# A change to a kernel

A Trainium2 kernel in Tile. Each change is traced through the code before it is run; then its result is given, and at the end why.

## The inputs

From the reference program:

~~~python
D_MODEL = 1024
BATCH = 1
SEQ = 256
DEPTH = 1
PLE_DIM = 256
GMLP_WIDTH = 1024
GMLP_GROUPS = 8
GMLP_CHUNK = 128
MOBA_HEADS = 8
MOBA_HEAD_DIM = 128
MOBA_WIDTH = MOBA_HEADS * MOBA_HEAD_DIM
MOBA_BLOCK = 256
MOBA_TOPK = 3
MOBA_QCHUNK = 32
REL_BUCKETS = 32
REL_MAX_DISTANCE = 1024
PEER_HEADS = 8
PEER_N_KEYS = 128
PEER_N_EXPERTS = PEER_N_KEYS * PEER_N_KEYS
PEER_TOPK = 16
PEER_KEY_DIM = 256
PEER_KEY_HALF = PEER_KEY_DIM // 2
PEER_TOK_CHUNK = 128
IN_WIDTHS = (GMLP_WIDTH, GMLP_WIDTH, MOBA_WIDTH, MOBA_WIDTH, MOBA_WIDTH, D_MODEL, D_MODEL)
IN_TOTAL = sum(IN_WIDTHS)
LN_EPS = 1e-5
NEG_INF = -1e30
_first_inputs = first_inputs
_narrow_inputs = first_inputs
DEPTH_2 = 2
N_MIXERS = 3
HEAD_DIM = 64
N_HEADS = D_MODEL // HEAD_DIM
D_FF = 4 * D_MODEL
ROPE_THETA = 10000.0
NORM_EPS = 1e-6
NEG_INF_2 = -1e30
NSA_KV_GROUPS = 4
NSA_CMP_LEN = 32
NSA_CMP_STRIDE = 16
NSA_CMP_HIDDEN = 4 * HEAD_DIM
NSA_SEL_LEN = 64
NSA_TOP_N = 16
NSA_WINDOW = 512
NSA_SEL_QBLOCK = 32
def setup_inputs(seed=0):
    out = dict(first_inputs(seed))
    for name, value in second_inputs(seed + 1).items():
        if name != "x":
            out[name + "_2"] = value
    for name, value in third_inputs(seed + 2).items():
        if name != "x":
            out[name + "_3"] = value
    return out
def setup_inputs(seed=0):
    import zlib
    import numpy as np
    out = dict(_drawn_inputs(seed))
    spreads = {}
    factors = {'norm_g_2': 8.0,
     'nsa_cmp_pos_2': 6.475,
     'fox_b_f_2': 3.433,
     'c_3': 3.462,
     'ada_w_3': 3.309,
     'ada_b_3': 8.0,
     'norm1_w_3': 8.0,
     'norm2_w_3': 8.0,
     'final_norm_w_3': 7.536,
     'm_w_in_3': 7.485,
     'm_i_bias_3': 24.396,
     'm_f_bias_3': 8.0,
     'm_conv_w_3': 8.0,
     'm_conv_b_3': 64.0,
     'm_norm_w_3': 8.0,
     'm_w_out_3': 7.55,
     'h_w_in_3': 6.355,
     'h_norm_w_3': 64.0,
     'h_w_out_3': 6.298,
     'ffn_w_gate_3': 6.019,
     'ffn_w_up_3': 5.619,
     'ffn_w_down_3': 5.657,
     'moe_router_3': 8.0,
     'moe_w_gate_3': 8.0,
     'moe_w_up_3': 7.524,
     'moe_w_down_3': 7.494}
    for name, (base, spread) in spreads.items():
        noise = np.random.default_rng([zlib.crc32(name.encode()), seed]).standard_normal(out[name].shape)
        drawn = base * np.exp(spread * noise) if base else spread * noise
        out[name] = jnp.asarray(drawn.astype(out[name].dtype))
    for name, factor in factors.items():
        out[name] = (out[name] * factor).astype(out[name].dtype)
    return out
~~~

## The kernel

This version passes the check below. Parts that the changes do not touch are left out, as marked.

~~~python
import math
from contextlib import ExitStack, contextmanager
from itertools import chain
import numpy as np
import concourse.bacc as bacc
import concourse.bass as bass
import concourse.tile as tile
from concourse import mybir
from concourse.bass_utils import run_bass_kernel_spmd
F32 = mybir.dt.float32
F32R = mybir.dt.float32r
I32 = mybir.dt.int32
U32 = mybir.dt.uint32
AF = mybir.ActivationFunctionType
OP = mybir.AluOpType
# ... lines 16 to 18 left out
T = 256
# ... lines 20 to 25 left out
GELS = 21
WHOLE = 20
ADDS = 4
LNV = 8
EPS = (1e-6, 1e-5)
BASE = ("warm", "rs_v", "rs_r", "rs_t", "sqk", "yk", "sq2", "icol")
# ... lines 32 to 37 left out
class Pack:
    def __init__(self):
        self.parts, self.at, self.n = [], {}, 0
# ... lines 41 to 45 left out
        self.at[name] = (self.n, a.shape[1])
# ... lines 47 to 183 left out
class Core:
    def __init__(self, tc, ctx, dram, vec_at):
        self.tc, self.nc, self.d = tc, tc.nc, dram
        nc = self.nc
        pool = lambda name, bufs, **k: ctx.enter_context(tc.tile_pool(name=name, bufs=bufs, **k))
        self.keep = pool("keep", 1)
        self.wp = pool("weights", 2)
        self.hn = pool("hn", 2)
        self.base = self.sm = pool("small", 2)
        self.pmm = pool("pmm", 2, space=PSUM)
        self.pac = pool("pac", 4, space=PSUM)
        self.pms = pool("pms", 2, space=PSUM)
        self.dr = pool("scratch", 1, space=DRAM)
        self.n = self.wide = 0
        self.kept = {}
        self.cst = self.keep.tile([128, CONST.n], F32, name="cst")
        nv = dram["vec"].shape[1]
        self.vecs = self.keep.tile([128, nv], F32, name="vecs")
        self.vec_at = vec_at
# ... lines 203 to 214 left out
    def big(self, shape=None, dt=F32, nm="a"):
# ... lines 216 to 218 left out
            t = self.sm.tile([128, WCH], dt, tag="wide", bufs=self.wide, name=self.name(nm))
        if shape is None:
# ... lines 221 to 229 left out
    def phase(self, name, wide, kept=()):
        before = self.wide, self.sm, self.kept
        self.wide = wide
        self.kept = {**self.kept, **{t: self.sm for t in kept}}
        with self.tc.tile_pool(name=name, bufs=2) as self.sm:
            yield
        self.wide, self.sm, self.kept = before
    def small(self, shape, dt=F32, tag="s", bufs=2):
        pool = self.base if tag in BASE else self.kept.get(tag, self.sm)
        return pool.tile([128] + list(shape), dt, tag=tag, bufs=bufs, name=self.name(tag))
# ... lines 240 to 276 left out
    def lin_chunk(self, src, x, kts=KT, apart=False):
# ... lines 278 to 280 left out
        if apart:
# ... lines 282 to 298 left out
    def add_sum(self, ps, col, x, first, last, ones="onesD", square=True):
        nc = self.nc
        n = x.shape[-1] // 128
        if square:
            sq = self.small([n * 128], tag="sqk", bufs=2)
            nc.scalar.activation(sq, x, AF.Square)
            x = sq
        for i in range(n):
            nc.tensor.matmul(ps[:, col + i:col + i + 1], x[:, i * 128:i * 128 + 128], self.C(ones)[:, :1],
                             start=first and i == 0, stop=last, skip_group_check=True)
# ... lines 309 to 311 left out
        v, r, t = (self.small([n], tag=g) for g in ("rs_v", "rs_r", "rs_t"))
        nc.scalar.activation(t, var, AF.Sqrt, bias=self.C(eps))
        nc.vector.tensor_scalar(v, var, eps, -0.5, op0=OP.add, op1=OP.mult)
        nc.vector.reciprocal(r, t)
        nc.vector.tensor_tensor(t, r, r, op=OP.mult)
        nc.vector.tensor_tensor(t, t, v, op=OP.mult)
        nc.vector.scalar_tensor_tensor(r, t, 1.5, r, op0=OP.add, op1=OP.mult)
        return r
    def warm_sqrt(self, x):
        self.nc.scalar.activation(self.small([1], tag="warm"), x, AF.Sqrt)
    def spread(self, ps, r):
        for i in range(r.shape[-1]):
            self.nc.tensor.matmul(ps[:, i * 128:i * 128 + 128], r[:, i:i + 1].to_broadcast([128, 128]),
                                  self.C("ident"), start=True, stop=True)
        return ps
    def rows_add(self, ps, x, first, last):
        self.nc.tensor.matmul(ps, self.C("onesD"), x, start=first, stop=last)
    def rstd_rows(self, sums, eps):
        return self.spread(self.ms_ps()[:, :T], self.rstd(sums[:, :2], eps))
    def squares(self, x):
        s = Squares(self)
        for j in range(4):
            s.add(x[:, 2 * j:2 * j + 2])
        return s
    def rms(self, x, sums, g, b=None, eps=1e-6):
        nc = self.nc
        r = self.rstd_rows(self.fold(sums), eps)
        hi, lo = self.big([KT, T], F32R, nm="nhi"), self.big([KT, T], F32R, nm="nlo")
        for k in range(KT):
            y = self.small([T], tag="yk", bufs=3)
            nc.vector.scalar_tensor_tensor(y, x[:, k], g[:, k:k + 1], r, op0=OP.mult, op1=OP.mult)
            if b is None:
                self.split(y, hi[:, k], lo[:, k])
            else:
                nc.scalar.activation(hi[:, k], y, AF.Identity, bias=b[:, k:k + 1])
                nc.vector.scalar_tensor_tensor(lo[:, k], y, b[:, k:k + 1], hi[:, k], op0=OP.add, op1=OP.subtract)
        return hi, lo
    def rms_whole(self, x, sums, g, b=None, eps=1e-6, out=None):
        nc = self.nc
        r = self.rstd_rows(self.fold(sums), eps)
        for k in range(KT):
            nc.vector.scalar_tensor_tensor(out[:, k], x[:, k], g[:, k:k + 1], r, op0=OP.mult, op1=OP.mult)
            if b is not None:
                nc.scalar.activation(out[:, k], out[:, k], AF.Identity, bias=b[:, k:k + 1])
        return out
    def layer_norm(self, r, mean, g, b, g_next=None):
        nc = self.nc
        sq = Squares(self, nc.vector)
        for k in range(KT):
            nc.vector.tensor_tensor(r[:, k], r[:, k], mean, op=OP.subtract)
            if k % 2:
                sq.add(r[:, k - 1:k + 1])
        gh, bh = g, b
        if g_next is not None:
            gh, bh = (self.small([KT], tag=t, bufs=1) for t in ("gh", "bh"))
            nc.gpsimd.tensor_tensor(gh, g, g_next, op=OP.mult)
            nc.gpsimd.tensor_tensor(bh, b, g_next, op=OP.mult)
        rs = self.rstd_rows(self.fold(sq), 1e-5)
        hi, lo = (self.big([KT, T], F32R, nm="lhi"), self.big([KT, T], F32R, nm="llo"))
        sq = Squares(self)
        for k in range(KT):
            y = self.small([T], tag="yk", bufs=3)
            c = slice(k, k + 1)
            nc.vector.tensor_tensor(y, r[:, k], rs, op=OP.mult)
            nc.scalar.activation(hi[:, k], y, AF.Identity, scale=gh[:, c], bias=bh[:, c])
            eng = nc.vector if k < LNV else nc.gpsimd
            eng.tensor_scalar(r[:, k], y, g[:, c], b[:, c], op0=OP.mult, op1=OP.add)
            if g_next is None:
                nc.vector.tensor_tensor(lo[:, k], r[:, k], hi[:, k], op=OP.subtract)
            else:
                nc.vector.scalar_tensor_tensor(lo[:, k], r[:, k], g_next[:, c], hi[:, k], op0=OP.mult, op1=OP.subtract)
                if k % 2:
                    sq.add(r[:, k - 1:k + 1])
        return sq, (hi, lo)
    def transpose(self, out, in_):
        self.nc.tensor.transpose(out, in_, self.C("ident"))
    def add_normed(self, x, src, gm, sq, g=None):
        nc = self.nc
        r = self.rstd_rows(self.fold(sq), 1e-6)
        rs = self.small([T], tag="rsb", bufs=1)
        nc.scalar.activation(rs, r, AF.Copy)
        nxt = Squares(self, None if g is not None else nc.vector)
        parts = (self.big([KT, T], F32R, nm="nhi"), self.big([KT, T], F32R, nm="nlo")) if g is not None else None
        for k in range(KT):
            m = self.small([T], tag="yk", bufs=3)
            nc.vector.scalar_tensor_tensor(m, src(k), gm[:, k:k + 1], rs, op0=OP.mult, op1=OP.mult)
            eng = nc.vector if k < ADDS else nc.gpsimd
            eng.tensor_tensor(x[:, k], x[:, k], m, op=OP.add)
            if g is not None:
                self.scaled(x, k, g, parts)
            if k % 2:
                nxt.add(x[:, k - 1:k + 1])
        return nxt, parts
    def scaled(self, x, k, g, parts):
        hi, lo = parts[0][:, k], parts[1][:, k]
        self.nc.scalar.activation(hi, x[:, k], AF.Copy, scale=g[:, k:k + 1])
        self.nc.vector.scalar_tensor_tensor(lo, x[:, k], g[:, k:k + 1], hi, op0=OP.mult, op1=OP.subtract)
    def fold(self, sq):
        ps = self.sums()
        n = len(sq.tiles)
        for i, t in enumerate(sq.tiles):
            for f in range(2):
                self.add_sum(ps, 0, t[:, f], i + f == 0, i == n - 1 and f == 1, square=False)
        return ps
    def inverse(self, sums, eps=1e-6):
        r = self.rstd(sums[:, :2], eps)
        col, row = self.small([2], tag="icol", bufs=1), self.small([T], tag="irow", bufs=1)
        self.nc.vector.tensor_copy(col, r)
        self.nc.scalar.activation(row, self.spread(self.ms_ps()[:, :T], r), AF.Copy)
        return col, row
    def accumulate(self, w, hid, ys, first, last, dts=range(8)):
        for dt in dts:
            cs = slice(dt * 128, dt * 128 + 128)
            self.mm3(ys[dt // 2][:, dt % 2], (w[0][:, cs], w[1][:, cs]), hid,
                     first and dt % 2 == 0, last, skip_group_check=True)
    def long_sum(self, n, hidden, srcs):
        ys = [self.ac_ps().rearrange("p (f t) -> p f t", f=2) for _ in range(4)]
        hs = {}
        for j in range(n + 1):
            if j < n:
                hs[j] = hidden(j)
            if j >= 1:
                i = j - 1
                w = self.wsplit(srcs[i], 2)
                h = hs.pop(i)
                dts = [range(8)] if i < n - 1 else [range(b, b + 1) for b in range(8)]
                for part in dts:
                    for f in range(2):
                        self.accumulate(w[f], (h[0][:, f], h[1][:, f]), ys, i == 0 and f == 0,
                                        i == n - 1 and f == 1, part)
        return ys
    def log_sigmoid(self, out, z):
        nc = self.nc
        nc.scalar.activation(out, z, AF.Abs)
        nc.scalar.activation(out, out, AF.Sigmoid)
        nc.scalar.activation(out, out, AF.Ln)
        nc.vector.scalar_tensor_tensor(out, z, 0.0, out, op0=OP.min, op1=OP.add)
class Squares:
    def __init__(self, c, eng=None):
        self.c, self.tiles, self.n, self.eng = c, [], 0, eng or c.nc.gpsimd
    def add(self, x):
        c = self.c
        if self.n == 3:
            sq = c.small([2, T], tag="sq2", bufs=3)
            for f in range(2):
                c.nc.scalar.activation(sq[:, f], x[:, f], AF.Square)
            self.tiles.append(sq)
            return
        sq = c.small([2, T], tag="sq2", bufs=3)
        c.nc.scalar.activation(sq, x, AF.Square)
        if self.n == 0:
            self.tiles.append(sq)
        else:
            self.eng.tensor_tensor(self.tiles[0], self.tiles[0], sq, op=OP.add)
# ... lines 466 to 477 stand in the diff
    with c.phase("peer", 0):
        return peer(c, x, hs, ada)
def mixers1(c, x):
    nc, d = c.nc, c.d
    alpha = 2.0 ** 0.25
    xT = d["xT"].rearrange("p (k t) -> p k t", k=KT)
    first = c.wsplit(d["w_va"][0], KT, [(x[:, h:h + 4], xT[:, h:h + 4]) for h in (0, 4)])
    xs = (c.big([KT, T], F32R, nm="xhi"), c.big([KT, T], F32R, nm="xlo"))
    for k in range(KT):
        c.split(x[:, k], xs[0][:, k], xs[1][:, k])
    def row(i, eng=nc.scalar):
        r = c.big([D], nm="row")
        src = d["rows"]
        eng.dma_start(r, bass.AP(tensor=src.tensor, offset=src.offset + i * D, ap=[[0, 128], [1, D]]))
        return r
    va = c.big([2, D], nm="va")
    for j in range(4):
        ps = c.tok_chunk(d["w_va"][j], xs, w=None if j else first)
        if j == 0:
            bva = row(0, nc.sync)
        if j == 2:
            c.load_constants()
        f = slice(j * 256, j * 256 + 256)
        nc.vector.tensor_tensor(va[:, :, f], ps, bva[:, None, f].to_broadcast([128, 2, 256]), op=OP.add)
        nc.scalar.activation(va[:, :, f], va[:, :, f], AF.Gelu)
    st = c.small([2, 16], tag="bn")
    for i in range(2):
        for j in range(2):
            nc.vector.bn_stats(st[:, i, j * 6:j * 6 + 6], va[:, i, j * 512:j * 512 + 512])
        nc.vector.bn_aggr(st[:, i, 12:14], st[:, i, 0:12].rearrange("p (a b) -> p a b", a=2))
    sc = c.small([2, 4], tag="bn2")
    nc.vector.tensor_scalar(sc[:, :, 0:1], st[:, :, 13:14], 1e-5, None, op0=OP.add)
    nc.scalar.activation(sc[:, :, 1:2], sc[:, :, 0:1], AF.Sqrt)
    nc.vector.reciprocal(sc[:, :, 2:3], sc[:, :, 1:2])
    nc.vector.tensor_tensor(sc[:, :, 3:4], sc[:, :, 0:1], sc[:, :, 2:3], op=OP.mult)
    nc.vector.tensor_tensor(sc[:, :, 3:4], sc[:, :, 3:4], sc[:, :, 2:3], op=OP.mult)
    nc.vector.tensor_scalar(sc[:, :, 3:4], sc[:, :, 3:4], -0.5, 1.5, op0=OP.mult, op1=OP.add)
    nc.vector.tensor_tensor(sc[:, :, 3:4], sc[:, :, 3:4], sc[:, :, 2:3], op=OP.mult)
    lg, lb = row(2), row(3)
    L = 383
    rows, low = c.big([8, 256], nm="relw"), c.small([L - 256], tag="bv", bufs=1)
    nc.gpsimd.memset(low, NEG)
    for h in range(0, 8, 2):
        ps = c.ms_ps().rearrange("p (h l) -> p h l", h=2)
# ... lines 522 to 627 left out
    for j in range(5):
        if j < 4:
            ps = c.lin_chunk(d["w_o"][j], m, apart=j == 3)
# ... lines 631 to 648 left out
def route(c, tt, tops, topi, eT, gT):
# ... lines 650 to 658 left out
    for dst, src, eng in ((cand, ts, nc.vector), (code, ti, nc.gpsimd)):
        for i in range(8):
            o, n = OFFS[i], ROWS[i]
            eng.tensor_tensor(dst[:, :, o:o + n], src[:, :, 1, :n],
                              src[:, :, 0, i:i + 1].to_broadcast([128, 8, n]), op=OP.add)
        o = OFFS[8]
        eng.tensor_tensor(dst[:, :, o:], src[:, :, 0, 8:16], src[:, :, 1, 0:1].to_broadcast([128, 8, 8]), op=OP.add)
# ... lines 666 to 702 left out
        c.transpose(ps, src.rearrange("p a b -> p (a b)"))
        nc.scalar.activation(dst[:, tt * 128:tt * 128 + 128], ps, AF.Copy)
def peer(c, h, hs, ada):
    scr = c.dr.tile([T // TB, 128, 128 * TB], F32, name="coef")
    ex = Experts(c, h, hs, scr)
    ada.load()
    with c.phase("route", 2, ("r2", "gel")):
        chosen(c, h, hs, ex, scr, ada)
    with c.phase("down", 3, ("r2", "gel")):
        embed(c, h, hs, ex)
        for j in range(64):
            ex.down(j)
            if j + GELS < 64:
                ex.up(j + GELS)
            if j > 1:
                ada.step()
        mean = c.ms_ps()[:, :T]
        for b in range(4):
            w = h[:, 2 * b:2 * b + 2]
            c.nc.vector.tensor_tensor(w, w, ex.ys[b], op=OP.add)
            for f in range(2):
                c.rows_add(mean, w[:, f], b + f == 0, b + f == 4)
    return c.layer_norm(h, mean, c.V("ln2_g"), c.V("ln2_b"), c.V("ng00"))
def chosen(c, h, hs, ex, scr, ada):
    nc, d = c.nc, c.d
    iota = c.C("iota")
    keys = c.small([256], tag="keys", bufs=1)
    nc.scalar.dma_start(keys, d["keys"])
    eT, gT = c.small([2, T], tag="eT", bufs=1), c.small([T], tag="gT", bufs=1)
    tops = [c.small([16, 16], tag="tops") for _ in range(2)]
    topi = [c.small([16, 16], U32, tag="topi") for _ in range(2)]
    sc = [c.big([16, 128], nm="psc") for _ in range(2)]
    for j in range(8):
        q = c.small([2, T], tag="r2", bufs=6)
        nc.scalar.activation(q, c.lin_chunk(d["w_pq"][j], hs), AF.Copy)
        ps = c.ac_ps().rearrange("p (a b n) -> p a b n", a=2, b=2)
        for tt in range(2):
            for s in range(2):
                nc.tensor.matmul(ps[:, tt, s], q[:, s, tt * 128:tt * 128 + 128], keys[:, s * 128:s * 128 + 128],
                                 start=True, stop=True)
        for tt in range(2):
            turn = nc.scalar.activation(sc[tt][:, 2 * j:2 * j + 2], ps[:, tt], AF.Copy)
            if j == 3 and tt:
                ada.start(turn)
            for i in (2 * j, 2 * j + 1):
                top16(nc, tops[tt][:, i], topi[tt][:, i], sc[tt][:, i])
    ups = chain.from_iterable(ex.steps(j, j < WHOLE) for j in range(GELS))
    run(ups, 16)
    for tt in range(2):
        for n in route(c, tt, tops[tt], topi[tt], eT, gT):
            run(ups, n)
    for tb in range(T // TB):
        stg = c.big([128, TB], nm="stg")
        for g in range(0, TB, 4):
            t0 = tb * TB + g
            bm = c.small([4, 128], tag="bm", bufs=3)
            nc.vector.tensor_tensor(bm, iota[:, None, :].to_broadcast([128, 4, 128]),
                                    eT[:, 1, t0:t0 + 4, None].to_broadcast([128, 4, 128]), op=OP.is_equal)
            ps = c.ac_ps()
            for i in range(4):
                am = c.small([128], tag="am", bufs=8)
                t = slice(t0 + i, t0 + i + 1)
                nc.vector.tensor_scalar(am, iota, eT[:, 0, t], gT[:, t], op0=OP.is_equal, op1=OP.mult)
                nc.tensor.matmul(ps[:, i * 128:i * 128 + 128], am, bm[:, i], start=True, stop=True)
            nc.scalar.activation(stg[:, :, g:g + 4].rearrange("p n t -> p t n"),
                                 ps.rearrange("p (t n) -> p t n", t=4), AF.Copy)
            run(ups, 1 if g == 12 else 2)
        nc.scalar.dma_start(scr[tb], stg.rearrange("p n t -> p (n t)"))
    run(ups, 16 * GELS)
def embed(c, h, hs, ex):
    nc, d = c.nc, c.d
    alpha = 2.0 ** 0.25
    pT = c.small([2, T], tag="r2", bufs=6)
    nc.scalar.dma_start(pT, d["pT"].rearrange("p (k t) -> p k t", k=2))
    pr = [c.small([2, T], F32R, tag="r2", bufs=6) for _ in range(2)]
    c.split(pT, pr[0], pr[1])
    w = c.wsplit(d["w_pp"][0], 2)
    for j in range(4):
        pp = c.mm_ps().rearrange("p (f t) -> p f t", f=2)
        for k in range(2):
            for f in range(2):
                cs = slice((2 * j + f) * 128, (2 * j + f) * 128 + 128)
                c.mm3(pp[:, f], (w[k][0][:, cs], w[k][1][:, cs]), (pr[0][:, k], pr[1][:, k]), k + f == 0, k == 1,
                      skip_group_check=True)
        pe = c.small([2, T], tag="r2", bufs=6)
        nc.scalar.activation(pe, pp, AF.Copy)
        if j == 2:
            ex.fetch(0)
        pg = c.lin_chunk(d["w_pg"][j], hs)
        sg = c.small([2, T], tag="r2", bufs=6)
        for f in range(2):
            g = 2 * j + f
            nc.scalar.activation(sg[:, f], pg[:, f], AF.Sigmoid, bias=c.V("ple_b_gate")[:, g:g + 1])
        nc.vector.tensor_tensor(pe, pe, sg, op=OP.mult)
        x = h[:, 2 * j:2 * j + 2]
        ex.turn = nc.vector.scalar_tensor_tensor(x, x, alpha, pe, op0=OP.mult, op1=OP.add)
class Experts:
    def __init__(self, c, h, hs, scr):
        self.c, self.h, self.hs, self.scr = c, h, hs, scr
        self.ys, self.gels, self.slabs, self.turn = None, {}, {}, None
    def steps(self, j, whole=False):
        c, hs = self.c, self.hs
        src = c.d["peer_u"][j]
        w = c.wraw(src) if whole else c.wsplit(src, 2 * KT)
        ps = c.mm_ps().rearrange("p (f t) -> p f t", f=2)
        for i in range(2):
            for k in range(KT):
                r = i * KT + k
                if whole:
                    c.nc.tensor.matmul(ps[:, i], w[:, r * 128:r * 128 + 128], self.h[:, k], start=k == 0,
                                       stop=k == KT - 1)
                else:
                    c.mm3(ps[:, i], w[r], (hs[0][:, k], hs[1][:, k]), k == 0, k == KT - 1)
                if r == 2 * KT - 1:
                    self.gels[j] = c.small([2, T], tag="gel", bufs=GELS)
                    c.nc.scalar.activation(self.gels[j], ps, AF.Gelu)
                yield
    def up(self, j):
        run(self.steps(j), 2 * KT)
# ... lines 822 to 859 left out
def run(steps, n):
    for _ in range(n):
        next(steps, None)
def skew(n, *steps):
    for t in range(n + max(w for w, _ in steps)):
        for w, f in steps:
# ... lines 866 to 869 left out
def squared_relu(c, x, sq, hs, l, g=None):
    nc, d = c.nc, c.d
    ps0, inv = [], []
    def evac(ps):
# ... lines 874 to 877 left out
        nc.scalar.activation(s, r, AF.Square)
# ... lines 879 to 887 left out
    squares = Squares(c, nc.vector)
    for b in range(4):
        squares.add(ys[b])
    return c.add_normed(x, lambda k: ys[k // 2][:, k % 2], c.V(f"ng{l}3"), squares, g)
def out_proj(c, src, o, x, g, g_next):
    m = c.big([3, 2, T], nm="mix")
    squares = Squares(c, c.nc.vector)
    for j in range(4):
        ps = c.lin_chunk(src[j], o, apart=j == 3)
        squares.add(ps)
        if j < 3:
            c.nc.scalar.activation(m[:, j], ps, AF.Copy)
    return c.add_normed(x, lambda k: (m[:, k // 2] if k < 6 else ps)[:, k % 2], g, squares, g_next)
# ... lines 901 to 916 left out
def nsa(c, x, sq, hs):
# ... lines 918 to 941 left out
    def compress():
        for kv, (src, eng) in enumerate(((kc, nc.vector), (vc, nc.gpsimd))):
            for g in range(4):
                rows = HALF[g % 2]
                for lh in range(2):
                    s_ = src[rows, g // 2, lh * 16:lh * 16 + 240].rearrange("p (c l) -> p l c", l=16)
                    eng.tensor_tensor(win[HALF[lh], kv, :, g * 15:g * 15 + 15], s_,
# ... lines 949 to 1026 left out
    steps = chain(compress(), compressed_scores())
# ... lines 1028 to 1030 left out
    next(steps)
    for j in range(4):
        rope(c, K(j), R("cosq"), R("sinq"), [(r, slice(0, 2), q[hh][r, 2 * j:2 * j + 2]) for hh, r in enumerate(HALF)])
        if j:
            next(steps, None)
    for br in range(2):
# ... lines 1037 to 1040 left out
        next(steps, None)
    gts = c.small([2, 48], tag="gts", bufs=1)
    ps = small_tok(c, d["nsa_g"], 48, hs)
    next(steps)
# ... lines 1045 to 1047 left out
    for br in range(2):
# ... lines 1049 to 1051 left out
        next(steps, None)
    for _ in steps:
# ... lines 1054 to 1188 left out
def block2(c, x, sq, hs):
    with c.phase("nsa", 8):
        sq, hs = nsa(c, x, sq, hs)
    with c.phase("mlp0", 8):
        sq, hs = squared_relu(c, x, sq, hs, 0, c.V("ng10"))
    with c.phase("fox", 8):
        sq, hs = fox(c, x, sq, hs)
    with c.phase("mlp1", 8):
        return squared_relu(c, x, sq, hs, 1)[0]
class Modulation:
    def __init__(self, c, mod):
        self.c, self.mod, self.at = c, mod, 0
# ... lines 1201 to 1207 left out
    def step(self):
# ... lines 1209 to 1214 left out
        for i in range(2):
            o = 2 * q + i
            nc.vector.scalar_tensor_tensor(w[:, i], w[:, i], 1.0, self.cond, op0=OP.mult, op1=OP.mult,
                                           accum_out=self.mod[:, l, o:o + 1])
        if q == 23:
            nc.vector.tensor_tensor(self.mod[:, l], self.mod[:, l], c.V(f"ada_b{l}"), op=OP.add)
def modulated(c, x, sums, w, scale, shift, out=None):
# ... lines 1222 to 1224 left out
    if out is None:
        return c.rms(x, sums, g, shift)
    return c.rms_whole(x, sums, g, shift, out=out)
def mlstm(c, x, sums, mod):
    nc, d = c.nc, c.d
    causal = c.C("causal")
    hs = modulated(c, x, sums, c.V("n1w0"), mod[:, 0, 8:16], mod[:, 0, 0:8])
# ... lines 1232 to 1281 left out
        nc.gpsimd.tensor_scalar(rr[:, 0:128], c.C("after"), lf[:, 0, h:h + 1], None, op0=OP.mult)
        nc.scalar.activation(rr[:, 128:256], c.C("one"), AF.Copy, scale=lf[:, 1, h:h + 1])
        nc.gpsimd.tensor_scalar(rr[:, 256:384], c.C("after"), lf[:, 1, h:h + 1], None, op0=OP.mult)
# ... lines 1285 to 1333 left out
        hd.add(h, SQ.pop(h))
        if h == 3:
            hd.norm(0, 4)
    skew(8, (0, rows), (2, weigh), (1, scores), (4, values), (3, turn), (5, heads), (1, decay))
    hd.norm(4, 4)
    return hd.out(x, d["m_out"], mod[:, 0, 16:24])
class Heads:
    def __init__(self, c, gate, w):
        self.c, self.w, self.gate = c, w, gate
        self.o = gate
        self.op = (c.big([KT, T], F32R, nm="ghi"), c.big([KT, T], F32R, nm="glo"))
        self.sums = c.sums()
    def take(self, h, po):
        c = self.c
        sq = c.small([T], tag="sqk", bufs=2)
        c.nc.scalar.activation(sq, po, AF.Square)
        c.nc.vector.scalar_tensor_tensor(self.o[:, h], po, self.w[:, h:h + 1], self.gate[:, h], op0=OP.mult, op1=OP.mult)
        return sq
    def add(self, h, sq):
        self.c.add_sum(self.sums, 2 * h, sq, True, True, "ones128", square=False)
    def norm(self, a, n):
        c = self.c
        r = c.rstd(self.sums[:, 2 * a:2 * a + 2 * n], 1e-6)
        for h in range(a, a + n, 2):
            ps = c.spread(c.ac_ps(), r[:, 2 * (h - a):2 * (h - a) + 4])
            for f in range(2):
                k = h + f
                o = self.o[:, k]
                c.nc.vector.tensor_tensor(o, o, ps[:, f * T:f * T + T], op=OP.mult)
                c.split(o, self.op[0][:, k], self.op[1][:, k])
    def out(self, x, src, mgate, each=None):
        return gated_out(self.c, x, self.op, src, mgate, each)
def gated_out(c, x, op, src, mgate, each=None):
    nc = c.nc
    squares = Squares(c)
    for j in range(4):
        ps = c.lin_chunk(src[j], op, apart=j == 3)
        if j and each is not None:
            each(j - 1)
        for f in range(2):
            k = 2 * j + f
            nc.vector.scalar_tensor_tensor(x[:, k], ps[:, f], mgate[:, k:k + 1], x[:, k], op0=OP.mult, op1=OP.add)
        squares.add(x[:, 2 * j:2 * j + 2])
    if each is not None:
        each(3)
    return squares
def add_gated(c, x, ys, mgate):
    squares = Squares(c, c.nc.vector)
    for k in range(KT):
        c.nc.vector.scalar_tensor_tensor(x[:, k], ys[k // 2][:, k % 2], mgate[:, k:k + 1], x[:, k],
                                         op0=OP.mult, op1=OP.add)
        if k % 2:
            squares.add(x[:, k - 1:k + 1])
    return squares
def swiglu(c, x, sums, mod):
    nc, d = c.nc, c.d
    hs = modulated(c, x, sums, c.V("n2w0"), mod[:, 0, 32:40], mod[:, 0, 24:32])
    ys = c.long_sum(11, lambda j: gated_hidden(c, d["ffn_gu"], j, hs), d["ffn_d"])
    return add_gated(c, x, ys, mod[:, 0, 40:48])
def gated_hidden(c, src, j, hs, gate=None):
    nc = c.nc
    h = (c.small([2, T], F32R, tag="hhi"), c.small([2, T], F32R, tag="hlo"))
    for i in range(2):
        ps = c.lin_chunk(src[2 * j + i], hs)
        s = c.small([T], tag="hs")
        nc.scalar.activation(s, ps[:, 0], AF.Silu)
        nc.vector.tensor_tensor(s, s, ps[:, 1], op=OP.mult)
        if gate is not None:
            nc.vector.tensor_tensor(s, s, gate[:, (2 * j + i) // 11], op=OP.mult)
        c.split(s, h[0][:, i], h[1][:, i])
    return h
def hgrn(c, x, sums, mod):
    nc, d = c.nc, c.d
    lev = c.small([LEVELS.n], tag="lev", bufs=1)
    nc.scalar.dma_start(lev, d["levels"])
    masks = lev[:, :1024].bitcast(I32).rearrange("p (a b) -> p a b", a=8)
    reset = lev[:, 1024:1280]
    hs = modulated(c, x, sums, c.V("n1w1"), mod[:, 1, 8:16], mod[:, 1, 0:8])
    f, q = c.big([KT, T], nm="hf"), c.big([KT, T], nm="hq")
    P = lambda j: c.lin_chunk(d["h_in"][j], hs)
    for j in range(4):
        nc.scalar.activation(f[:, 2 * j:2 * j + 2], P(4 + j), AF.Copy)
    kk, lg, bc, bk = (c.big([KT, T], nm=t) for t in ("hk", "lg", "bc", "bk"))
    for j in range(2):
        w = slice(4 * j, 4 * j + 4)
        nc.scalar.activation(kk[:, w], f[:, w], AF.Sigmoid, scale=-1.0)
        nc.scalar.activation(lg[:, w], f[:, w], AF.Abs)
        nc.scalar.activation(lg[:, w], lg[:, w], AF.Sigmoid)
    for j in range(4):
        nc.scalar.activation(q[:, 2 * j:2 * j + 2], P(j), AF.Silu)
    A = c.big([KT, 2, 128], nm="A")
    Ao = c.small([KT, 128], tag="Ao", bufs=1)
    nc.gpsimd.memset(A, 0.0)
    X = {}
    fl = lambda t: t.rearrange("p k t -> p (k t)")
# ... lines 1429 to 1501 left out
    sq = {}
# ... lines 1503 to 1515 left out
    route = Router(c, x, mod)
    return route.finish(hd.out(x, d["h_out"], mod[:, 1, 16:24], route.add))
class Router:
    def __init__(self, c, x, mod):
        self.c, self.x = c, x
        nc = c.nc
        shift, scale = mod[:, 1, 24:32], mod[:, 1, 32:40]
        self.g = c.small([KT], tag="mg")
        nc.vector.scalar_tensor_tensor(self.g, scale, 1.0, c.V("n2w1"), op0=OP.add, op1=OP.mult)
        self.rw = c.V("router").rearrange("p (k e) -> p k e", k=KT)
        self.xg = c.hn.tile([128, KT, T], F32, tag="hn", bufs=2, name=c.name("xg"))
        self.xt = c.big([2, D], nm="xt")
        self.row = c.small([D], tag="shift", bufs=1)
        for b in range(2):
            ps = c.spread(c.ac_ps(), shift[:, 4 * b:4 * b + 4])
            nc.scalar.activation(self.row[:, b * 512:b * 512 + 512], ps, AF.Copy)
        ps = c.ac_ps()[:, :8]
        for k in range(KT):
            nc.tensor.matmul(ps, shift[:, k:k + 1].to_broadcast([128, 128]), self.rw[:, k], start=k == 0, stop=k == KT - 1)
        self.bias = c.small([8], tag="rbias", bufs=1)
        nc.vector.tensor_copy(self.bias, ps)
        self.lg = c.mm_ps()[:8, :T]
    def add(self, j):
# ... lines 1539 to 1547 left out
        nc.scalar.activation(self.xt[:, :, j * 256:j * 256 + 256], ps, AF.Copy)
    def finish(self, sq):
# ... lines 1550 to 1559 left out
        found = places(c, lg)
        parts = (c.big([2, D], F32R, nm="xhi"), c.big([2, D], F32R, nm="xlo"))
        for tt in range(2):
            for a in range(0, D, 512):
                w = slice(a, a + 512)
                t = self.xt[:, tt, w]
                nc.vector.scalar_tensor_tensor(t, t, r[:, tt:tt + 1], self.row[:, w], op0=OP.mult, op1=OP.add)
                c.split(t, parts[0][:, tt, w], parts[1][:, tt, w])
        return parts, found
def places(c, lg):
    nc = c.nc
    top, tf, mk = (c.hold([2, 8], t) for t in ("top", "tf", "mk"))
    ti = c.hold([2, 8], "ti", U32)
    oh = c.hold([2, 2, 8], "oh")
    for tt in range(2):
        nc.vector.max(top[:, tt], lg[:, tt])
        nc.vector.max_index(ti[:, tt], top[:, tt], lg[:, tt])
    nc.vector.tensor_copy(tf, ti)
    nc.vector.tensor_tensor(oh, c.C("iota")[:, None, None, :8].to_broadcast([128, 2, 2, 8]),
                            tf[:, :, 0:2, None].to_broadcast([128, 2, 2, 8]), op=OP.is_equal)
    nc.vector.tensor_tensor(mk, oh[:, :, 0], oh[:, :, 1], op=OP.add)
    ps = c.ms_ps()[:, :32]
    both = mk.rearrange("p a e -> p (a e)")
    nc.tensor.matmul(ps[:, 0:16], c.C("upto"), both, start=True, stop=False, skip_group_check=True)
    nc.tensor.matmul(ps[:, 8:16], c.C("one"), mk[:, 0], start=False, stop=True, skip_group_check=True)
    slot, gt = (c.hold([2, 8], t) for t in ("slot", "gt"))
    nc.vector.tensor_tensor(slot, mk, ps[:, 0:16].rearrange("p (a e) -> p a e", a=2), op=OP.mult)
    nc.vector.tensor_scalar(slot, slot, -1.0, None, op0=OP.add)
    w = c.hold([2, 4], "w")
    nc.vector.tensor_tensor(w[:, :, 1:2], top[:, :, 1:2], top[:, :, 0:1], op=OP.subtract)
    nc.scalar.activation(w[:, :, 1:2], w[:, :, 1:2], AF.Exp)
    nc.vector.tensor_scalar(w[:, :, 2:3], w[:, :, 1:2], 1.0, None, op0=OP.add)
    nc.vector.reciprocal(w[:, :, 0:1], w[:, :, 2:3])
    nc.vector.tensor_tensor(w[:, :, 1:2], w[:, :, 1:2], w[:, :, 0:1], op=OP.mult)
    nc.vector.tensor_tensor(oh, oh, w[:, :, 0:2, None].to_broadcast([128, 2, 2, 8]), op=OP.mult)
    nc.vector.tensor_tensor(gt, oh[:, :, 0], oh[:, :, 1], op=OP.add)
    ps = c.ms_ps()[:, :8]
    for tt in range(2):
        nc.tensor.matmul(ps, c.C("one"), mk[:, tt], start=tt == 0, stop=tt == 1)
    most = c.hold([1], "most")
    nc.vector.tensor_reduce(most, ps, axis=AX.X, op=OP.max)
    mosti = c.hold([1], "mosti", I32)
    nc.vector.tensor_copy(mosti, most)
    return slot, gt, mosti
def moe(c, x, xt, found, mod):
# ... lines 1605 to 1617 stand in the diff
    if first:
        io = c.small([128], tag="iota2", bufs=1)
        nc.vector.tensor_scalar(io, iota, float(first), None, op0=OP.add)
        iota = io
    mm = nc.tensor.matmul
    def gather(pr):
        pm = c.small([2, 2, 128], F32R, tag="pm")
        for i in range(2):
            for tt in range(2):
                nc.vector.tensor_scalar(pm[:, tt, i], iota, slot[:, tt, 2 * pr + i:2 * pr + i + 1], None, op0=OP.is_equal)
        xe = tuple(c.big([KT, 2, 128], F32R, nm="xe") for _ in range(2))
        for k in range(KT):
            ps = c.ac_ps().rearrange("p (a n) -> p a n", a=2)
            cs = slice(k * 128, k * 128 + 128)
            for b in range(2):
                for tt in range(2):
                    mm(ps[:, b], xt[b][:, tt, cs], pm[:, tt].rearrange("p a n -> p (a n)"),
                       start=tt == 0, stop=tt == 1)
            nc.scalar.activation(xe[0][:, k], ps[:, 0].rearrange("p (a n) -> p a n", a=2), AF.Copy)
            nc.vector.tensor_copy(xe[1][:, k], ps[:, 1].rearrange("p (a n) -> p a n", a=2))
        return [[t[:, :, i] for t in xe] for i in range(2)]
    def back(e):
        sp = c.ac_ps()[:, :T]
        for tt in range(2):
            pg = c.small([128], tag="pg")
            nc.vector.tensor_scalar(pg, iota, slot[:, tt, e:e + 1], gt[:, tt, e:e + 1], op0=OP.is_equal, op1=OP.mult)
            c.transpose(sp[:, tt * 128:tt * 128 + 128], pg)
        s = (c.small([T], F32R, tag="shi"), c.small([T], F32R, tag="slo"))
        c.split(sp, s[0], s[1])
        return s
    def gate_up(e, j, xe):
        n = 512 if j < 5 else 256
        ps = c.mm_ps()[:, :n]
        for u in range(n // 256):
            ks = WCH // n
            w = c.wsplit(d["moe_gu"][e, 2 * j + u], ks)
            for k in range(ks):
                kk = u * ks + k
                mm(ps, xe[0][:, kk], w[k][0], start=kk == 0, stop=False)
                mm(ps, xe[1][:, kk], w[k][0], start=False, stop=False)
                mm(ps, xe[0][:, kk], w[k][1], start=False, stop=kk == KT - 1)
        m = n // 2
        h = c.small([256], tag="eh", bufs=3)[:, :m]
        nc.scalar.activation(h, ps[:, :m], AF.Silu)
        nc.vector.tensor_tensor(h, h, ps[:, m:], op=OP.mult)
        return h
    def turn(j, h, hT):
        m = h.shape[-1] // 128
        tp = c.ac_ps()[:, :m * 128]
        for i in range(m):
            c.transpose(tp[:, i * 128:i * 128 + 128], h[:, i * 128:i * 128 + 128])
        c.split(tp.rearrange("p (a n) -> p a n", n=128), hT[0][:, 2 * j:2 * j + m], hT[1][:, 2 * j:2 * j + m])
    def down(e, j, hT, half):
        m = 2 if j < 5 else 1
        w = c.wsplit(d["moe_d"][e, :, 2 * j * D:(2 * j + m) * D], m)
        for i in range(m):
            f = 2 * j + i
            for b in range(2):
                cs = slice(b * 512, b * 512 + 512)
                mm(half[b], hT[0][:, f], w[i][0][:, cs], start=f == 0, stop=False)
                mm(half[b], hT[1][:, f], w[i][0][:, cs], start=False, stop=False)
                mm(half[b], hT[0][:, f], w[i][1][:, cs], start=False, stop=f == 10)
    def scatter(ye, S, sq=None):
        for b in range(4):
            ps = c.ac_ps().rearrange("p (f t) -> p f t", f=2)
            for f in range(2):
                k = 2 * b + f
                cs = slice(k * 128, k * 128 + 128)
                c.mm3(ps[:, f], (ye[0][:, cs], ye[1][:, cs]), S, True, True)
            for f in range(2):
                k = 2 * b + f
                nc.vector.scalar_tensor_tensor(x[:, k], ps[:, f], mgate[:, k:k + 1], x[:, k], op0=OP.mult, op1=OP.add)
# ... lines 1690 to 1695 stand in the diff
        hs = {}
        for j in range(6):
            hs[j] = gate_up(e, j, xe)
            if j:
                turn(j - 1, hs.pop(j - 1), hT)
            if j == 2 and late:
                scatter(*late.pop())
            if j == 4:
                S = back(e)
        half = [c.ms_ps(), c.ms_ps()]
        for j in range(6):
            down(e, j, hT, half)
            if j == 0:
                turn(5, hs.pop(5), hT)
            if j == 2 and not todo and e < 7:
                todo = gather(e // 2 + 1)
        ye = (c.small([D], F32R, tag="yhi", bufs=1), c.small([D], F32R, tag="ylo", bufs=1))
        for b in range(2):
            cs = slice(b * 512, b * 512 + 512)
            c.split(half[b], ye[0][:, cs], ye[1][:, cs])
        late.append((ye, S))
    scatter(*late.pop(), sq)
def block3(c, x, sums, mod, out):
    with c.phase("mlstm", 9):
        sums = mlstm(c, x, sums, mod)
    with c.phase("ffn", 8):
# ... lines 1722 to 1728 stand in the diff
            c.nc.vector.scalar_tensor_tensor(x[:, k], x[:, k], c.V("fnw")[:, k:k + 1], r, op0=OP.mult, op1=OP.mult)
            if k % 2:
                c.nc.sync.dma_start(out[:, (k - 1) * T:(k + 1) * T], x[:, k - 1:k + 1].rearrange("p k t -> p (k t)"))
def build(nc, tc, dram, vec_at, out):
    with ExitStack() as ctx:
        c = Core(tc, ctx, dram, vec_at)
        x = c.keep.tile([128, KT, T], F32, name="x")
        mod = c.keep.tile([128, 2, 48], F32, name="mod")
        ada = Modulation(c, mod)
        sums, hs = block1(c, x, ada)
        sums = block2(c, x, sums, hs)
        block3(c, x, sums, mod, out)
def kernel(x, p, w_in, b_in, gmlp_ln_g, gmlp_ln_b, gmlp_w_s, gmlp_b_s, w_proj_a, w_proj_b, w_out,
           ln1_g, ln1_b, rel_bias, peer_w_q, peer_sub_keys, peer_u, peer_v, ple_w_proj, ple_w_gate,
           ple_b_gate, ln2_g, ln2_b, norm_g_2, mlp_w_up_2, mlp_w_down_2, nsa_w_in_2, nsa_cmp_pos_2,
           nsa_cmp_w1_2, nsa_cmp_w2_2, nsa_w_out_2, fox_w_in_2, fox_b_f_2, fox_w_out_2, swa_w_in_2,
           swa_b_in_2, swa_sinks_2, swa_w_out_2, swa_b_out_2, c_3, ada_w_3, ada_b_3, norm1_w_3,
           norm2_w_3, final_norm_w_3, m_w_in_3, m_i_bias_3, m_f_bias_3, m_conv_w_3, m_conv_b_3,
           m_norm_w_3, m_w_out_3, h_w_in_3, h_lb_logits_3, h_norm_w_3, h_w_out_3, ffn_w_gate_3,
           ffn_w_up_3, ffn_w_down_3, moe_router_3, moe_w_gate_3, moe_w_up_3, moe_w_down_3):
    arrays, vec_at = prepare(**{k: v for k, v in locals().items()})
    nc = bacc.Bacc("TRN2", target_bir_lowering=False, num_devices=1, dynamic_dma_scratch_size=4096)
    dram = {k: nc.dram_tensor("in_" + k, v.shape, mybir.dt.from_np(v.dtype), kind="ExternalInput").ap()
            for k, v in arrays.items()}
    out = nc.dram_tensor("out_y", (128, KT * T), F32, kind="ExternalOutput").ap()
    with tile.TileContext(nc) as tc:
        build(nc, tc, dram, vec_at, out)
    if not nc.is_finalized():
        nc.finalize()
    r = run_bass_kernel_spmd(nc, [{"in_" + k: v for k, v in arrays.items()}], core_ids=[0])
    y = np.asarray(r.results[0]["out_y"]).reshape(128, KT, T)
    return np.ascontiguousarray(y.transpose(2, 1, 0)).reshape(1, T, D)
~~~

## The check

Each version is built for the chip and then run in the instruction-level simulator with its race detector on. The run must end, and the outputs must be finite and agree with the reference within bounds. A version can fail by a data race, a semaphore race, a deadlock, NaN or inf, wrong values, a read of memory that it has not written, or a refusal by the build. The simulator fills memory that was never written with NaN and refuses most reads of bytes that still belong to an earlier tile. Tile gives a tile its slot at its first write; tiles of one tag take their slots in the order in which the code first writes them, while other ready work may be reordered; a deadlock over slots is found when the kernel is built.

## Change 1, to the kernel above

~~~diff
--- before.py
+++ after.py
@@ -466,12 +466,6 @@
         if self.n == 2:
             c.warm_sqrt(sq[:, 0, :1])
         self.n += 1
-    def again(self, x):
-        a, b = self.tiles
-        for j in range(4):
-            self.c.nc.scalar.activation(b if j else a, x[:, 2 * j:2 * j + 2], AF.Square)
-            if j in (1, 2):
-                self.eng.tensor_tensor(a, a, b, op=OP.add)
 def block1(c, x, ada):
     with c.phase("mix1", 9):
         hs = mixers1(c, x)
@@ -1605,13 +1599,13 @@
     nc, d = c.nc, c.d
     slot, gt, mosti = found
     sq = Squares(c, nc.vector)
-    experts_of(c, x, mod, xt, slot, gt, 0, sq)
-    n = nc.values_load(mosti[0:1, 0:1], min_val=0, max_val=T)
-    with c.tc.If(n > 128):
-        experts_of(c, x, mod, xt, slot, gt, 128)
-        sq.again(x)
+    def crowded():
+        n = nc.values_load(mosti[0:1, 0:1], min_val=0, max_val=T)
+        with c.tc.If(n > 128):
+            experts_of(c, x, mod, xt, slot, gt, 128)
+    experts_of(c, x, mod, xt, slot, gt, 0, sq, crowded)
     return sq
-def experts_of(c, x, mod, xt, slot, gt, first, sq=None):
+def experts_of(c, x, mod, xt, slot, gt, first, sq=None, between=None):
     nc, d = c.nc, c.d
     iota = c.C("iota")
     mgate = mod[:, 1, 40:48]
@@ -1690,6 +1684,8 @@
             if sq is not None:
                 sq.add(x[:, 2 * b:2 * b + 2])
     todo, late = gather(0), []
+    if between is not None:
+        between()
     for e in range(8):
         xe = todo.pop(0)
         hT = tuple(c.small([11, 128], F32R, tag=t) for t in ("ehi", "elo"))
@@ -1722,7 +1718,7 @@
         sums = swiglu(c, x, sums, mod)
     with c.phase("hgrn", 10):
         xt, found = hgrn(c, x, sums, mod)
-    with c.phase("moe", 4):
+    with c.phase("moe", 6):
         sq = moe(c, x, xt, found, mod)
         r = c.rstd_rows(c.fold(sq), 1e-6)
         for k in range(KT):
~~~

### Trace

1. The hunks, in order.
 - `Squares.again` is removed. It touched the two `sq2` tiles and read `x`.
 - `moe`: the conditional second pass becomes the closure `crowded`, passed to one outer `experts_of(..., 0, sq, crowded)`. The read of `mosti` and the `tc.If` move earlier.
 - `experts_of` gains `between=None`.
 - After `todo, late = gather(0), []` it calls `between()`. The pass for slots 128 and up then runs while the outer pair of `xe` tiles (tag `wide`) is alive.
 - The moe phase has `wide` at 6 instead of 4.

2. Names and recursion. `crowded` takes `nc`, `c`, `x`, `mod`, `xt`, `slot` and `gt` from `moe`, all bound before the call. The outer call passes first=0, sq, between=crowded. The inner call passes first=128 with `sq=None` and `between=None`, so `if between is not None` is false there and nothing recurses. The inner `todo`, `late` and `iota` are locals of a separate call, so the outer `iota` stays the 0-based one. This closes.

3. The removed method. Is `again` called elsewhere? The only printed call is `sq.again(x)`, removed in the same diff. Was it needed because squares were taken before x was complete? Formerly the outer pass added squares in its last scatter and the inner pass changed x afterwards. Now every inner `scatter` writes x inside the If, and the squares come from the outer `scatter(*late.pop(), sq)`, the last writer of x before the fold. For b=0..3, both halves of `x[:, 2*b:2*b+2]` are updated and then `sq.add` reads them, so the sums see x after both passes. With the If not taken, this is the old path exactly. The recomputation is not missed.

4. Values of x. Each expert adds `ps * mgate` to x. Outer selection matches `slot` to 0..127, inner to 128..255 through `iota2`; the sets are disjoint. Order changes from outer-then-inner to inner-then-outer, which alters fp32 rounding only. Neither pass reads x as input to its experts: gather reads `xt`, and `back` reads `slot` and `gt`. Starting the inner pass early therefore takes no stale input.

5. The condition. `mosti` is written in `places` by `nc.vector.tensor_copy(mosti, most)`, before `found` is returned from hgrn. The load now comes earlier, but after that producer in the code, and Tile puts in the wait. Its storage comes from `c.hold`, whose body is left out; the old code read the same tile later in this same moe phase, so its life covers the earlier point. Closed.

6. Wide slots. One `xe` tile is [8,2,128] fp32 = 2048 elements, 8 KiB, and a gather makes two. The outer gather(0) holds two of six throughout the If. Inner trips:
 - gather(0) takes two, making four live.
 - At e=1, `down` with j=2, `todo` is empty, so gather(1) takes two more: six live.
 - Both gate_up sets for the inner first pair have been issued by then, so that pair is released when its reads finish.
 - At e=3, gather(2) needs two. The released inner pair supplies them.
 - At e=5, gather(3) takes the inner gather(1) pair. At e=7 the guard `e < 7` stops it.
 Peak demand is 2 + 4 = 6, equal to the new bound. With four it would have been tight: the outer pair would leave only two.

7. Does slot reuse follow a strict ring, so that inner gather(2), the seventh tile of the tag, must wait for the first, which is the outer pair? That would be a cycle, since the outer pair is read only after the If. Tile allocates from a free pool of slots, so a tile takes any released slot, not the slot of its predecessor six back. First-write order within the tag is outer gather(0), inner 0..3, outer 1..3, which is the code order and is satisfiable. By inner gather(2) the inner first pair has no reader outstanding that depends on gather(2): gate_up for e=0 and e=1 takes mm PSUM, weight and `eh` tiles. No slot cycle follows.

8. After the If, outer e=0,1 read the old pair. Outer gather(1) then finds four slots formerly held by inner pairs, all released in the block. If the block is skipped those slots were never filled. Either path must leave a state that later waits can meet; releases inside an If followed by use outside already happened in the printed old code, where the fold and its PSUM tiles followed the If. No printed line breaks this balance.

9. Other tags open at the If. `pm` is read only by the matmuls in gather, and all evacuations of the outer gather(0) come before the call in the code, so neither `pm` nor `ac_ps` is needed across it. `late` is empty, `S` is unset, `hT` and `half` are not yet made, and no weight tile is taken by the outer pass. Thus `ehi`/`elo`, `eh`, `pg`, `shi`/`slo`, and the single-slot `yhi`/`ylo` all start fresh inside, and the inner final `scatter(*late.pop(), sq)` drains its pair before the If ends. At outer e=0, `late` is the outer list and empty, so `if j == 2 and late` skips. No tile except `xe` spans the block.

10. `sq` itself: `Squares(c, nc.vector)` only makes Python state; no `sq2` tile exists until the outer last scatter. Four adds use n=0..3: first tile kept, two folded in, the fourth appended, giving the two tiles fold expects. `sq2` has three slots; the second tile is added into tile 0, and its slot is then free for the fourth. Unchanged from the old main path.

11. PSUM banks and engines. The inner pass takes the same pools (2 pmm, 4 pac, 2 pms) and holds none from outside, so its peak equals the outer one. Accumulation groups are closed at the boundary: gather's last matmul has `stop=tt == 1`, and no group is open across the If. The Trainium skill says a matmul with `first_mm` clears the written bits of the whole bank; with no open group there is nothing to damage.

12. Is `xt` (the hi/lo pair from the router) still alive for later outer gathers? It is read by inner gathers as well, as before; its last reader is now outer gather(3), still in the moe phase. The old code's inner gathers read it even later. Closed.

13. Space. Growth is two tiles of 8 KiB, 48 KiB of wide instead of 32. The printed moe tags otherwise hold `ehi`+`elo` 22 KiB (11*128*4 = 5632 bytes, four of them), `yhi`+`ylo` 8, `pm` 4, `shi`+`slo` 4, `eh` 3, `pg` 1, `iota2` 0.5: about 90.5 KiB. The hgrn phase needs 80 KiB of wide alone plus `lev` 5, `Ao` 4 and `shift` 4, about 93 KiB before its left-out tags. moe is below a phase that fits under the same outer pools, so the build has the room.

14. Weighing. The riskiest access is the read of the outer `xe` pair after a whole conditional pass that recycles the same tag. It is closed by `with c.phase("moe", 6)`, which gives 2 held plus 4 rotating slots, with free-pool allocation. The sums are closed by the position of the outer last scatter. Residual doubt lies in slot bookkeeping across the If. The forecast is that the version passes.

Verdict before the run: it passes the check (chance of passing: 80 in 100).

### Result

The version deadlocked.

~~~text
DeadlockException: Deadlock detected!
Tile xe_3724_26278 (needed by I-26270, BassTileConditionalBlock from kernel.py::1604) is waiting for a slot of tag 'wide' of pool 'moe' (bufs=6); only 2 of that tag's slots are held (by xe_3712_26198, xe_3713_26199), but this control-flow block can't start until as many are free as its body uses.
If the tiles on a line above must be live at the same time, raise bufs= for their tag or give some of them another tag.
  line 1750, in kernel: with tile.TileContext(nc) as tc:
~~~

## Trying a fix

The message says the block at the `tc.If` waits on tag 'wide' of pool 'moe', bufs=6, with two slots held by xe_3712 and xe_3713. Those are the pair of the outer `gather(0)`, read only after `between()`. The block must find free as many slots as its body uses before it starts. The inner pass makes 4 gathers of 2, so 8 `xe` tiles; the body likely counts as using all 6 slots, and certainly more than the 4 free. The call of `between()` set this off. Six slots fit the peak of live tiles, not this start rule, and more bufs likely enlarge the claim up to 8. The held pair needs its own tag; `wide` then returns to 4, as before, and the space stays at six tiles.

~~~diff
--- before.py
+++ after.py
@@ -1620,5 +1620,8 @@
             for tt in range(2):
                 nc.vector.tensor_scalar(pm[:, tt, i], iota, slot[:, tt, 2 * pr + i:2 * pr + i + 1], None, op0=OP.is_equal)
-        xe = tuple(c.big([KT, 2, 128], F32R, nm="xe") for _ in range(2))
+        if pr == 0 and between is not None:
+            xe = tuple(c.small([KT, 2, 128], F32R, tag="xe0", bufs=2) for _ in range(2))
+        else:
+            xe = tuple(c.big([KT, 2, 128], F32R, nm="xe") for _ in range(2))
         for k in range(KT):
             ps = c.ac_ps().rearrange("p (a n) -> p a n", a=2)
@@ -1719,5 +1722,5 @@
     with c.phase("hgrn", 10):
         xt, found = hgrn(c, x, sums, mod)
-    with c.phase("moe", 6):
+    with c.phase("moe", 4):
         sq = moe(c, x, xt, found, mod)
         r = c.rstd_rows(c.fold(sq), 1e-6)
~~~

The pair alive across the block takes both slots of `xe0`, so no slot of `wide` is held when the block starts. Its body has 4 such slots, as in the version that passed. The outer pass later makes only gathers 1 to 3 from `wide`, at most 4 live. Space is 32 + 16 = 48 KiB, what the change asked for. Residual risk: that total beside left-out pools, or a second held tag that this message hid. Chance of passing: 86 in 100.

The patched version passed the check.

The run confirms that moving the outer pair to `xe0`, with `wide` at 4, removes the deadlock; the patched version was not run on a chip. The patch cures the fault and keeps the squares in the outer pass and `again` removed. It gives up two `wide` slots for the later outer gathers. The run does not show how many slots the body claims of six, and whether `xe0` alone with `wide` at 6 would pass is untested.

## Why change 1 failed

The deciding rule comes from the message of the first run: a conditional block starts only when each tag from which its body takes tiles has, apart from the slots held by tiles that its body does not use, as many slots as its body uses. A slot held for a reader that has to come after the block never becomes free in time. Before change 1 the order protected these lines: the outer `experts_of` stood complete in front of the `If`, so every outer `xe` pair had its last reader before the block.

On a chip. The build stops while the instructions are being ordered, so no program exists and nothing reaches a chip.

The trace in hindsight. Steps 6 and 7 went wrong. Step 6 counted "2 + 4 = 6, equal to the new bound", treating the tiles of the block as slots taken one by one while it runs. Step 7 asked whether the outer pair closes a cycle and dismissed it with "a tile takes any released slot". Free-pool reuse holds for single tiles; nothing had shown that a conditional block may start with part of its slots and rotate the rest.

Step 8 looked at the state the block leaves behind, not at its entry. Its comparison with the old code does not reach this case, because there no outer `xe` pair still awaited a reader when the `If` began. Step 14 repeated the count as "2 held plus 4 rotating slots"; it named slot bookkeeping as residual doubt, yet still forecast a pass.

Step 9 had the useful fact, "No tile except `xe` spans the block", which holds for the tags from which the block's body takes tiles; `x`, `xt`, `slot` and `gt` are live across the block too. The passing run of the patched version fits it: once that pair had its own tag, no other tag stopped the block.

To carry over. When a conditional block is moved between the write and the later reads of a tile that its body does not use, subtract that held tile from the tag's `bufs` and compare the rest with all the slots the block's body uses, since the block needs them free of such tiles before it starts.
